# A change to a kernel

A Trainium2 kernel in raw Bass. Each change is traced through the code before it is run; then its result is given, and at the end why.

## The inputs

From the reference program:

~~~python
D_MODEL = 1024
BATCH = 1
SEQ = 256
DEPTH = 2
GRID_W = 64
CTX_LEN = 256
N_MIXERS = 2
HEAD_DIM = 64
NORM_EPS = 1e-6
ATTN_SCALE = HEAD_DIM ** -0.5
A_HEADS = 16
A_KV_HEADS = 4
A_GROUP = A_HEADS // A_KV_HEADS
A_WIDTH = A_HEADS * HEAD_DIM
A_KV_WIDTH = A_KV_HEADS * HEAD_DIM
A_IN = 2 * A_WIDTH + 2 * A_KV_WIDTH
ROPE_THETA = 10000.0
ROPE_AXIS_DIM = HEAD_DIM // 2
ROPE_HALF = ROPE_AXIS_DIM // 2
Q_BLOCK = 128
B_HEADS = 16
B_WIDTH = B_HEADS * HEAD_DIM
B_IN = 4 * B_WIDTH
WIN_R = 8
WIN_C = 16
N_A_LAYERS = (DEPTH + N_MIXERS - 1) // N_MIXERS
N_B_LAYERS = DEPTH // N_MIXERS
N_HEADS = 16
HEAD_DIM_2 = D_MODEL // N_HEADS
MOBA_BLOCK = 256
MOBA_TOPK = 3
N_BUCKETS = 32
MAX_DISTANCE = 128
D_FF = 2816
N_EXPERTS = 8
TOP_K = 2
D_FF_EXPERT = 3584
N_DENSE = (DEPTH + 1) // 2
N_MOE = DEPTH // 2
RMS_EPS = 1e-6
NEG_BIG = -1e30
_drawn_inputs = setup_inputs
def setup_inputs(seed=0):
    out = dict(first_inputs(seed))
    for name, value in second_inputs(seed + 1).items():
        if name != "x":
            out[name + "_2"] = value
    return out
def setup_inputs(seed=0):
    import zlib
    import numpy as np
    out = dict(_drawn_inputs(seed))
    spreads = {}
    factors = {'norm_g': 8.0,
     'a_q_norm_g': 4.456,
     'a_k_norm_g': 8.0,
     'b_rpb': 34.095,
     'final_norm_2': 7.937}
    for name, (base, spread) in spreads.items():
        noise = np.random.default_rng([zlib.crc32(name.encode()), seed]).standard_normal(out[name].shape)
        drawn = base * np.exp(spread * noise) if base else spread * noise
        out[name] = __import__('jax').numpy.asarray(drawn.astype(out[name].dtype))
    for name, factor in factors.items():
        out[name] = (out[name] * factor).astype(out[name].dtype)
    return out
~~~

## The kernel

This version passes the check below. Parts that the changes do not touch are left out, as marked.

~~~python
from contextlib import ExitStack
import numpy as np
import concourse.bass as bass
from concourse import mybir
ALU = mybir.AluOpType
ACT = mybir.ActivationFunctionType
AX = mybir.AxisListType
F32 = mybir.dt.float32
F32R = mybir.dt.float32r
I32 = mybir.dt.int32
U32 = mybir.dt.uint32
P = 128
D = 1024
CH = D // P
TOK = 256
TT = TOK // P
HEADS, HD = 16, 64
PAIRS = HEADS // 2
# ... lines 19 to 25 left out
UW = 2048
NRAW, NSPLIT = 3, 3
# ... lines 28 to 34 left out
QKV_ORDER = [0, 2, 4, 1, 3, 5]
V_NORM, V_BMOD, V_MIX, V_FFN, V_C = 0, 16, 64, 80, 96
NVEC = 112
def shape_constants():
    f = np.float32
    tok = np.arange(TOK)
    inv = f(10000.0) ** (-np.arange(0, 32, 2, dtype=f) / f(32))
    ang = np.stack([(tok // GRID_W).astype(f)[:, None] * inv, (tok % GRID_W).astype(f)[:, None] * inv], 1)
# ... lines 43 to 63 left out
def build(nc, A, out):
    scratch = nc.dram_tensor("t5_rows", [HEADS, T5W], F32, kind="Internal").ap()
# ... lines 66 to 70 left out
    units, at, unit_at = [], {}, {}
    def columns(name, w, blocks=None):
        at.setdefault(name, len(units))
        for cb in blocks or range(w.shape[1] // 512):
            for half in range(2):
                unit_at[name, cb, half] = len(units)
                rows, cols = slice(half * 512, half * 512 + 512), slice(cb * 512, cb * 512 + 512)
                units.append((w[rows, cols].rearrange("(c p) n -> p c n", p=P), 4))
# ... lines 79 to 82 left out
        for cb in range(w.shape[1] // 512):
# ... lines 84 to 90 left out
    def columns_by_half(name, w):
        at[name] = len(units)
        for half in range(2):
            for cb in range(2):
                unit_at[name, cb, half] = len(units)
                rows, cols = slice(half * 512, half * 512 + 512), slice(cb * 512, cb * 512 + 512)
                units.append((w[rows, cols].rearrange("(c p) n -> p c n", p=P), 4))
    columns("qkv0", w_qkv[0], QKV_ORDER)
    columns_by_half("o0", w_o[0])
# ... lines 100 to 114 left out
    columns("qkv1", w_qkv[1], QKV_ORDER)
    columns_by_half("o1", w_o[1])
    NS = len(units)
    blocks_of = {"a_in": [4] * 5, "a_out": [4] * 2, "b_in": [4] * 8, "b_out": [2] * 2, "qkv0": [4, 4, 2, 4, 4, 2],
                 "o0": [2] * 2, "qkv1": [4, 4, 2, 4, 4, 2], "o1": [2] * 2}
    group_engine, group_at = [], {}
    used_by = [None] * NS
    single = 0
    for name in ("mod0", "a_in", "a_out", "b_in", "b_out", "qkv0", "o0", "ff", "qkv1", "o1"):
        group_at[name] = len(group_engine)
        def mod_used(name, cb):
            for half in range(2):
                used_by[unit_at[name, cb, half]] = ("w_used", len([u for u in used_by if u and u[0] == "w_used"]) + 1)
        if name == "mod0":
            for cb in range(4):
                mod_used(name, cb)
            single = 8
            continue
        if name == "ff":
            for j in range(HF):
                for kind, who in ((1, "act"), (3, "dve")):
                    group_engine.append(who)
                    used_by[ff_at[kind, j]] = ("group_product_ready", len(group_engine))
                single += 1
                used_by[ff_at[2, j]] = ("w_used", single)
# ... lines 140 to 146 stand in the diff
            continue
        for pos, n in enumerate(blocks_of[name]):
            cb = QKV_ORDER[pos] if name in ("qkv0", "qkv1") else pos
            single += 1
            group_engine += ["dve" if name[1:] in ("_out", "0", "1") else "act"] * n
            used_by[unit_at[name, cb, 0]] = ("w_used", single)
            used_by[unit_at[name, cb, 1]] = ("group_product_ready", len(group_engine))
            for l, c in mods_after.get((name, cb), []):
                mod_used(f"mod{l}", c)
                single += 2
# ... lines 157 to 178 stand in the diff
    top = ExitStack()
    with top:
        semaphores = {}
        def sem(name):
            if name not in semaphores:
                semaphores[name] = top.enter_context(nc.semaphore(name))
            return semaphores[name]
        def sb(name, shape, dt=F32, ctx=top):
            return ctx.enter_context(nc.sbuf_tensor(name, shape, dt))
        bank = [top.enter_context(nc.psum_tensor(f"bank{i}", [P, 512], F32)) for i in range(8)]
        raw = sb("raw", [P, NRAW, UW])
        w_hi = sb("w_hi", [P, NSPLIT, UW], F32R)
        w_lo = sb("w_lo", [P, NSPLIT, UW], F32R)
# ... lines 192 to 211 left out
        h_hi = sb("h_hi", [P, CH, 2 * TOK], F32R, ahead)
        h_lo = sb("h_lo", [P, CH, 2 * TOK], F32R, ahead)
        prob = sb("prob", [P, 3, 512], F32, ahead)
        prob_t = sb("prob_t", [P, 2, 512], F32, ahead)
# ... lines 216 to 226 left out
        q_a = sb("q_a", [P, PAIRS, 2 * TOK], F32, lay_a)
# ... lines 228 to 237 left out
        q_b = sb("q_b", [P, PAIRS, TOK], F32, lay_b)
        k_b = sb("k_b", [P, PAIRS, 2 * TOK], F32, lay_b)
# ... lines 240 to 243 left out
        with ExitStack() as attended_place:
            att_hi = sb("att_hi", [P, PAIRS, TOK], F32R, attended_place)
            att_lo = sb("att_lo", [P, PAIRS, TOK], F32R, attended_place)
        q_2 = sb("q_2", [P, PAIRS, TOK], F32, lay_2)
        k_2 = sb("k_2", [P, PAIRS, TOK], F32, lay_2)
        v_2 = sb("v_2", [P, TT, D], F32, lay_2)
        bias_t = sb("bias_t", [P, HEADS // 2, T5W], F32, lay_2)
# ... lines 251 to 303 left out
        def x_done_in(name, t=TT - 1):
            return emptied["dve"], emptied_by(group_at[name] + sum(blocks_of[name]) - 1)[1] - (TT - 1 - t)
# ... lines 306 to 308 left out
        def unit_view(ring, n, a):
            return ring[:, n % NRAW, :].rearrange("p (a n) -> p a n", a=a)
# ... lines 311 to 326 left out
        hi_ready, lo_ready, w_used = sem("w_hi_ready"), sem("w_lo_ready"), sem("w_used")
# ... lines 328 to 331 left out
        product = sem("group_product_ready")
        emptied = {"act": sem("bank_emptied_act"), "dve": sem("bank_emptied_dve")}
        def attention_plan():
            plans = {}
            ua = []
            for p in range(PAIRS):
# ... lines 338 to 340 left out
            for p in range(PAIRS):
                for par in range(2):
                    ua.append((2 * p + par, [(t, TOK + t * P, TOK, TOK, t * TOK) for t in range(TT)], PAIRS + p))
            plans["a"] = ua
            plans["b"] = [u for u in ua if u[2] < PAIRS]
            plans["s"] = [(h, [(0, 0, 0, P, 0), (1, P, 0, TOK, P)], h // 2) for h in range(HEADS)]
# ... lines 347 to 349 left out
        LAG = {"a": 2, "b": 2, "s": 3, "m": 2}
        SPLIT_LAG = {"a": 4, "b": 4, "s": 5, "m": 4}
        def attended(part, st, p):
            if st in filled:
                return (att_hi, att_lo)[part][:, p, :]
            ring = (h_hi, h_lo)[part]
            return ring[:, p % PAIRS, p // PAIRS * TOK:(p // PAIRS + 1) * TOK]
# ... lines 357 to 368 left out
        norm_tiles = {"n0": 4, "n1": 4, "f1": 2, "n2": 2, "n3": 2, "n4": 2, "n5": 2, "n6": 2}
        whole = ("n0", "n1", "n2", "n3", "n4")
        signals = {"squares": norm_tiles, "mean": {st: 1 for st in norm_tiles}, "root": {st: 1 for st in norm_tiles},
                   "diag": {st: norm_tiles[st] for st in whole}}
        for role in ("transposed", "h_full", "h_hi", "h_lo"):
# ... lines 374 to 377 left out
        for role in ("scores", "prob", "prob_turned", "prob_t", "mixed"):
            signals[role] = {st: len(plans[st]) for st in "absm"}
        for role in ("gated", "out_hi", "out_lo"):
            signals[role] = {st: plans[st][-1][2] + 1 for st in "absm"}
        stage_sem = {role: sem(role) for role in signals}
        def reached(st, role, n):
            stages = list(signals[role])
# ... lines 385 to 391 stand in the diff
        def t5_bias(h):
            if h < HEADS // 2:
                return [(0, 0, P, bias_t[:, h, 0:P]), (1, P, TOK, bias_t[:, h, P:T5W])]
            c = TT * (h - HEADS // 2)
            return [(0, 0, P, bias_b[:, c, TOK:TOK + P]), (1, P, TOK, bias_b[:, c + 1, TOK:2 * TOK])]
        def softplus_slot(h):
            return softplus[:, h % 4, 0:T5W]
# ... lines 399 to 416 left out
        def _(sp):
            def load_unit(n):
                ap, a = units[n]
                if n >= NRAW + NFIRST:
                    sp.wait_ge(lo_ready, raw_unit_before(n) + 1)
# ... lines 422 to 436 left out
            def load_t5_bias():
                sp.wait_ge(sem("t5_rows_stored"), 16)
                for h in range(HEADS):
# ... lines 440 to 454 left out
            for n in range(NS):
                if n == at["b_out"] + 2:
                    wait_used(sp, unit_at["b_in", 5, 1])
                    load_near_bias(range(BIAS_RING))
                if n == at["b_out"] + 3:
                    load_near_bias(range(BIAS_RING, HEADS))
                if n == at["o0"]:
                    sp.wait_ge(sem("f1_x_done"), 2)
                    load_t5_bias()
                if n == at["o1"] + 3:
# ... lines 465 to 492 left out
        def _(act):
# ... lines 494 to 497 left out
            rows = [(V_C, A["c"].rearrange("l (c p) -> (l c) p", p=P)),
# ... lines 499 to 503 left out
            for r0, src in rows:
# ... lines 505 to 508 left out
            load(work[0:BUCKETS, 3, 0:HEADS], A["rel_bias_2"], "t5_landed")
# ... lines 510 to 514 left out
            def split(upto):
                while state["split"] < min(upto, NS):
# ... lines 517 to 520 left out
                    nc.scalar.activation(w_hi[:, m % NSPLIT, :], raw_unit(m), ACT.Copy).then_inc(hi_ready, 1)
# ... lines 522 to 532 left out
            nc.scalar.activation(prob[0:HEADS, 0, 0:T5W], bank[7][0:HEADS, 0:T5W], ACT.Copy).then_inc(sem("t5_copied"), 1)
            act.wait_ge(sem("t5_copied"), 1)
            act.dma_start(scratch, prob[0:HEADS, 0, 0:T5W]).then_inc(sem("t5_rows_stored"), 16)
            def keep_mod_row(l, cb):
                wait_used(act, unit_at[f"mod{l}", cb, 1])
# ... lines 538 to 550 left out
            def norm(st, tiles, x_done, read_before):
# ... lines 552 to 556 left out
                for c in range(CH):
                    if l is not None and c % 2:
                        act.wait_ge(*reached(st, "transposed", c + 1))
                        act.wait_ge(sem("gain_ready"), l + 1)
                        if c >= 2:
                            act.wait_ge(*reached(st, "h_lo", c - 1))
                        for w in range(tiles // TT):
                            cols = slice(w * TOK, (w + 1) * TOK)
                            last = nc.scalar.activation(work[:, c % 2, cols], bank[4 + c % 4][:, cols], ACT.Identity,
# ... lines 566 to 570 left out
                    nc.scalar.activation(h_hi[:, c, 0:tiles * P], work[:, c % 2, 0:tiles * P], ACT.Copy).then_inc(stage_sem["h_hi"], 1)
            def evacuate(name, pos, i, evac):
                cb = QKV_ORDER[pos] if name in ("qkv0", "qkv1") else pos
                g = group_at[name] + sum(blocks_of[name][:pos]) + i
                act.wait_ge(product, g + 1)
                evac(cb, i, bank[g % 4]).then_inc(emptied["act"], 1)
            def linear(name, blocks, evac, after=None):
                for pos in range(blocks):
                    split(step_unit(name, pos, 1) + 3)
                    for i in range(blocks_of[name][pos]):
                        evacuate(name, pos, i, evac)
                    if after:
                        after(pos)
            def attention(st, evac=None, split_limit=NS):
                plan, lag = plans[st], LAG[st]
# ... lines 586 to 588 left out
                for i in range(n + SPLIT_LAG[st] + 1):
                    if st in filled:
                        for name, pos, half, j in fill(st, i - 1):
                            if half:
                                evacuate(name, pos, j, evac)
                    if i < n:
                        h, segs, _ = plan[i]
# ... lines 596 to 616 left out
                    u = i - lag
                    if 0 <= u < n:
                        w = sum(x[3] for x in plan[u][1])
# ... lines 620 to 623 left out
                          .then_inc(stage_sem["prob_t"], 1)
                    u = i - SPLIT_LAG[st]
                    if u in ends:
                        p = ends[u]
                        act.wait_ge(*reached(st, "gated", p + 1))
                        nc.scalar.activation(attended(0, st, p), gated_slot(p), ACT.Copy).then_inc(stage_sem["out_hi"], 1)
                    if st in filled:
# ... lines 631 to 647 left out
            def mods(name, cb):
                for l, c in mods_after.get((name, cb), []):
                    for half in range(2):
                        split(unit_at[f"mod{l}", c, half] + 3)
                    keep_mod_row(l, c)
            def turn_a(cb):
                mods("a_in", cb)
                if 1 <= cb <= 3:
                    for tt in range(4):
# ... lines 657 to 659 left out
                        cols = slice(tt * P, (tt + 1) * P)
                        if cb - 1 < 2:
                            last = nc.scalar.activation(q_a[:, (cb - 1) * 4:cb * 4, cols], src, ACT.Copy, scale=HD ** -0.5)
                        else:
                            last = nc.scalar.activation(k_a[:, :, cols], src, ACT.Copy)
# ... lines 665 to 667 left out
            linear("a_in", 5, evac_a, turn_a)
            attention("a")
# ... lines 670 to 684 left out
            linear("b_in", 8, evac_b, lambda cb: mods("b_in", cb))
            attention("b")
            split(at["b_out"] + 4)
            split(at["qkv0"] + 2)
# ... lines 689 to 694 left out
            def evac_qkv(flip):
                def evac(cb, i, b):
                    c = cb % 2 * 4 + i
                    if cb < 2:
                        src = flipped(b) if flip else b[:, 0:TOK].rearrange("p (t n) -> p t n", t=TT)
                        return nc.scalar.activation(q_2[:, c, :].rearrange("p (t n) -> p t n", t=TT), src,
                                                    ACT.Copy, scale=HD ** -0.5)
                    if cb < 4:
                        return nc.scalar.activation(k_2[:, c, :], b[:, 0:TOK], ACT.Copy)
# ... lines 704 to 710 stand in the diff
            norm("n3", 2, lambda t: x_done_in("o0", t), last_unit["o0"])
            g0 = group_at["ff"]
            for j in range(HF):
                split(ff_at[1, j] + 3)
                act.wait_ge(product, g0 + 2 * j + 1)
                if j >= 2:
                    act.wait_ge(emptied["dve"], emptied_by(g0 + 2 * j - 3)[1])
                nc.scalar.activation(hid_s[:, j % 2, :], bank[(g0 + 2 * j) % 4][:], ACT.Silu).then_inc(emptied["act"], 1)
                split(ff_at[3, j] + 3)
                act.wait_ge(emptied["dve"], emptied_by(g0 + 2 * j + 1)[1])
                if j >= 2:
                    wait_used(act, ff_at[2, j - 2])
                nc.scalar.activation(hid_hi[:, j % 2, :], hid_f[:, j % 2, :], ACT.Copy).then_inc(sem("ff_hid_hi"), 1)
# ... lines 724 to 731 stand in the diff
                    act.wait_ge(*x_done(t))
                    if t:
                        act.wait_ge(*reached(st, "squares", t))
                    nc.scalar.activation(scratch(t), xs[:, t, :], ACT.Square, accum_out=stat[:, t:t + 1]).then_inc(stage_sem["squares"], 1)
            def round_unit(v, n):
                act.wait_ge(x_landed[n % 6], v * (16 * NV // 6) + 16 * (n // 6 + 1))
                act.wait_ge(x_split_free, v * NV + n + 1)
                nc.scalar.activation(ring6(w_hi, w_hi_x, n, 1)[:, 0, :], ring6(raw, raw_x, n, 1)[:, 0, :], ACT.Copy).then_inc(x_hi_ready, 1)
            squares("n5", TT, lambda t: x_done_in("o1", t), lambda t: prob[:, 0:2, :].rearrange("p a n -> p (a n)"))
# ... lines 741 to 764 left out
            def visit(v, last):
# ... lines 766 to 768 left out
                steps = visit_steps(last)
                for n, kind, j, half in steps:
# ... lines 771 to 800 left out
        def _(dve):
# ... lines 802 to 807 left out
            def split(upto):
                while state["split"] < min(upto, NS):
                    m = state["split"]
                    dve.wait_ge(hi_ready, m + 1)
                    nc.vector.tensor_tensor(w_lo[:, m % NSPLIT, :], raw_unit(m),
                                            w_hi[:, m % NSPLIT, :].bitcast(F32), ALU.subtract).then_inc(lo_ready, 1)
# ... lines 814 to 826 left out
            for w in range(2):
                for t in range(TT):
# ... lines 829 to 834 left out
                    for half in range(2):
                        last = nc.vector.tensor_tensor(o4[:, :, half, :], s4[:, :, half, :], g4[:, :, 1 - half, :], ALU.mult)
# ... lines 837 to 842 left out
            def gains(l):
                dve.wait_ge(sem("mod_ready"), 4 * l + 4)
                for w in range(2):
                    last = nc.vector.scalar_tensor_tensor(gain[:, l, :, w], mod[:, l, CH:2 * CH, w], 1.0,
# ... lines 847 to 859 left out
            def norm(st, tiles, scale, shift, read_before):
# ... lines 861 to 866 left out
                def rest(c):
                    dve.wait_ge(*reached(st, "h_hi", c + 1))
                    if not (shared and c % 2):
                        dve.wait_ge(*reached(st, "h_full", c // 2 + 1 if shared else c + 1))
                    nc.vector.tensor_tensor(h_lo[:, c, 0:width], work[:, c % 2, 0:width],
                                            h_hi[:, c, 0:width].bitcast(F32), ALU.subtract).then_inc(stage_sem["h_lo"], 1)
                for c in range(CH):
# ... lines 874 to 877 left out
                    if c >= 2:
                        dve.wait_ge(*reached(st, "h_lo", c - 1))
                    for w in range(tiles // TT):
                        cols = slice(w * TOK, (w + 1) * TOK)
                        if shift:
                            last = nc.vector.tensor_scalar(work[:, c % 2, cols], bank[4 + c % 4][:, cols], scale(c, w),
                                                           shift(c, w), ALU.mult, ALU.add)
                        else:
                            last = nc.vector.tensor_scalar(work[:, c % 2, cols], bank[4 + c % 4][:, cols], scale(c, w),
# ... lines 887 to 900 left out
            def attention(st, gate, read_before=None, split_limit=NS, raw_free_at=None):
                plan, lag = plans[st], LAG[st]
                ends, n = group_ends(st), len(plan)
                if read_before is not None:
                    wait_used(dve, read_before)
                def finish(i):
                    u = i - lag - 2
                    if u in ends:
                        p = ends[u]
                        dve.wait_ge(*reached(st, "mixed", u + 1))
# ... lines 911 to 917 stand in the diff
                        else:
                            ins = nc.vector.tensor_copy(o, b[:, 0:TOK])
                        ins.then_inc(stage_sem["gated"], 1)
                    u = i - SPLIT_LAG[st] - 1
                    if u in ends:
                        p = ends[u]
                        dst, hi = attended(1, st, p), attended(0, st, p)
                        dve.wait_ge(*reached(st, "out_hi", p + 1))
                        dve.wait_ge(*reached(st, "gated", p + 1))
                        nc.vector.tensor_tensor(dst, work[:, 2 + p % 2, 0:TOK], hi.bitcast(F32), ALU.subtract)\
                          .then_inc(stage_sem["out_lo"], 1)
                for i in range(n + SPLIT_LAG[st] + 2):
                    if st in filled:
                        finish(i)
                    if i < n:
                        h, segs, _ = plan[i]
# ... lines 934 to 974 left out
                    if st not in filled:
                        finish(i)
                    else:
                        before = state["split"]
                        split(min(units_ready(st, i - 1), split_limit))
                        if raw_free_at is not None and before < raw_free_at <= state["split"]:
                            dve.wait_ge(lo_ready, raw_free_at)
                            for k in range(4):
                                dve.nop().then_inc(x_raw_free, 1)
            def residual(name, st, tiles, gates):
                g0 = group_at[name]
                for cb in range(2):
                    split(at[name] + 4 if name in ("o0", "o1") else at[name] + 2 * cb + 4)
                    cols = slice(cb * 512, (cb + 1) * 512)
                    for t in range(tiles):
                        g = g0 + cb * tiles + t
                        dve.wait_ge(product, g + 1)
                        x = xs[:, t, cols]
                        if gates:
                            tmp = work[:, g % 2, :]
                            if g - g0 >= 2:
                                dve.wait_ge(sem(st + "_x_done"), g - g0 - 1)
                            ins = nc.vector.tensor_tensor(tmp, bank[g % 4][:], gate_b[:, gates(t), cols], ALU.mult)
                            ins.then_inc(emptied["dve"], 1)
                            dve.wait_ge(emptied["dve"], emptied_by(g)[1])
                            ins = nc.vector.tensor_tensor(x, x, tmp, ALU.add)
                        else:
                            ins = nc.vector.tensor_tensor(x, x, bank[g % 4][:], ALU.add)
                            ins.then_inc(emptied["dve"], 1)
# ... lines 1004 to 1012 left out
            for cb in range(5):
                split(unit_at["a_in", cb, 1] + 3)
                ahead_to = unit_at["a_in", cb + 1, 1] + 1 if cb < 4 else at["a_out"] + 2
# ... lines 1016 to 1022 left out
                for tt in range(4):
# ... lines 1024 to 1027 left out
                    dve.wait_ge(emptied["act"], group_at["a_in"] + j + 1)
# ... lines 1029 to 1066 left out
            def gate_a(p, b, o):
                w = p // PAIRS
                return nc.vector.tensor_tensor(o, b[:, 0:TOK], z_a[:, p % PAIRS, w * TOK:(w + 1) * TOK], ALU.mult)
            dve.wait_ge(emptied["act"], group_at["a_out"])
            attention("a", gate_a, last_unit["a_in"])
# ... lines 1072 to 1076 left out
            for cb in range(8):
                split(unit_at["b_in", cb, 1] + 3)
# ... lines 1079 to 1081 left out
            dve.wait_ge(emptied["act"], emptied_by(group_at["b_in"] + 31)[1])
            attention("b", gate_bx, last_unit["b_in"])
            add_gates(4, 6)
            dve.wait_ge(sem("gate_ready"), 6)
            residual("b_out", "b", 2, lambda t: 0)
            r = roots("f1", TT)
            dve.wait_ge(sem("final_gain_landed"), 16)
            for t in range(TT):
                nc.vector.scalar_tensor_tensor(xs[:, t, :], xs[:, t, :], r[:, t:t + 1], gate_b[:, 1, :], ALU.mult, ALU.mult)\
# ... lines 1091 to 1097 stand in the diff
            norm("n3", 2, lambda c, w: vec_t[:, V_FFN + c:V_FFN + c + 1], None, last_unit["o0"])
            g0 = group_at["ff"]
            for j in range(HF):
                split(ff_at[1, j] + 3)
                split(ff_at[3, j] + 3)
                dve.wait_ge(product, g0 + 2 * j + 2)
                dve.wait_ge(emptied["act"], emptied_by(g0 + 2 * j)[1])
# ... lines 1105 to 1107 left out
                nc.vector.tensor_tensor(hid_f[:, j % 2, :], hid_s[:, j % 2, :], bank[(g0 + 2 * j + 1) % 4][:], ALU.mult)\
                  .then_inc(emptied["dve"], 1)
                dve.wait_ge(emptied["dve"], emptied_by(g0 + 2 * j + 1)[1])
# ... lines 1111 to 1116 left out
            split(at["qkv1"] + 2)
            for t in range(TT):
                for half in range(2):
                    if (t, half) == (1, 1):
                        wait_used(dve, last_unit["ff"])
                    else:
                        dve.wait_ge(sem("ff_out_ready"), 2 * t + half + 1)
                    x = xs[:, t, half * 512:(half + 1) * 512]
# ... lines 1125 to 1136 stand in the diff
            dve.wait_ge(lo_ready, NS)
            dve.nop().then_inc(x_raw_free, 1)
            residual("o1", "o1", 2, None)
            dve.wait_ge(*x_done_in("o1"))
            for i in range(4):
                dve.nop().then_inc(sem("x_added"), 1)
            chain = [0]
# ... lines 1144 to 1152 left out
            def rest_unit(v, n):
                dve.wait_ge(x_hi_ready, v * NV + n + 1)
                nc.vector.tensor_tensor(ring6(w_lo, w_lo_x, n, 1)[:, 0, :], ring6(raw, raw_x, n, 1)[:, 0, :],
                                        ring6(w_hi, w_hi_x, n, 1)[:, 0, :].bitcast(F32), ALU.subtract).then_inc(x_raw_free, 1)
            def first_rests(n):
                dve.wait_ge(x_hi_ready, n + 1)
                nc.vector.tensor_tensor(ring6(w_lo, w_lo_x, n, 1)[:, 0, :], ring6(raw, raw_x, n, 1)[:, 0, :],
                                        ring6(w_hi, w_hi_x, n, 1)[:, 0, :].bitcast(F32), ALU.subtract).then_inc(first_rest[1], 1)
# ... lines 1161 to 1195 left out
            def gathered(n):
                for b in range(2):
                    dve.wait_ge(sem("xe_hi_ready"), 2 * n + b - 1)
                    cols = slice(4 * b, 4 * b + 4)
                    nc.vector.tensor_tensor(xe_lo[:, cols, :].rearrange("p c s -> p (c s)"), bank[6 + b][:],
                                            xe_hi[:, cols, :].rearrange("p c s -> p (c s)").bitcast(F32), ALU.subtract)\
# ... lines 1202 to 1276 left out
        def _(pool):
# ... lines 1278 to 1296 left out
            for h in range(HEADS):
# ... lines 1298 to 1302 left out
            root("n2", TT)
            root("n3", TT)
            for h in range(HEADS):
                pool.wait_ge(sem(f"bias_landed_{h % BIAS_RING}"), (64 + 32) * (HEADS // BIAS_RING))
# ... lines 1307 to 1309 left out
            root("n4", TT)
# ... lines 1311 to 1316 left out
            for n in (0, 2, 4):
                pool.wait_ge(x_hi_ready, n + 1)
                nc.gpsimd.tensor_tensor(ring6(w_lo, w_lo_x, n, 1)[:, 0, :], ring6(raw, raw_x, n, 1)[:, 0, :],
                                        ring6(w_hi, w_hi_x, n, 1)[:, 0, :].bitcast(F32), ALU.subtract).then_inc(first_rest[0], 1)
            root("n6", TT)
        @block.tensor
        def _(pe):
            def three(out_, a_hi, a_lo, b_hi, b_lo, start, stop):
                nc.tensor.matmul(out_, a_hi, b_hi, start=start, stop=False)
                nc.tensor.matmul(out_, a_hi, b_lo, start=False, stop=False)
                return nc.tensor.matmul(out_, a_lo, b_hi, start=False, stop=stop)
# ... lines 1328 to 1331 left out
            nc.tensor.matmul(bank[7][0:HEADS, 0:T5W], work[0:BUCKETS, 3, 0:HEADS], work[0:BUCKETS, 2, 0:T5W],
                             start=True, stop=True).then_inc(sem("t5_rows"), 1)
            def mod_unit(l, cb, half):
                m = unit_at[f"mod{l}", cb, half]
                pe.wait_ge(lo_ready, m + 1)
# ... lines 1337 to 1344 left out
                hi, lo = unit_view(w_hi, m, 4), unit_view(w_lo, m, 4)
                for c in range(4):
                    k = 4 * half + c
                    nc.tensor.matmul(mod_bank(l, cb)[0:4, :], c_parts[:, k, :], hi[:, c, :], start=(k == 0), stop=False)
                    ins = nc.tensor.matmul(mod_bank(l, cb)[0:4, :], c_parts[:, k, :], lo[:, c, :], start=False, stop=(k == CH - 1))
                ins.then_inc(w_used, 1)
# ... lines 1351 to 1365 left out
            def norm(st, tiles):
                pe.wait_ge(*reached(st, "diag", tiles))
                for c in range(CH):
                    if c >= 4:
                        pe.wait_ge(*reached(st, "h_lo", c - 3))
                    for t in range(tiles):
                        last = nc.tensor.matmul(bank[4 + c % 4][:, t * P:(t + 1) * P], xs[:, t, c * P:(c + 1) * P], diag[:, t, :],
                                                start=True, stop=True)
                    last.then_inc(stage_sem["transposed"], 1)
                pe.wait_ge(*reached(st, "h_lo", CH // 2))
            def half_group(name, pos, half, i, form, first=None):
                m = step_unit(name, pos, half)
                if i == 0:
                    pe.wait_ge(lo_ready, m + 1)
# ... lines 1380 to 1386 stand in the diff
                b = bank[g % 4]
                for c in range(4):
                    k = 4 * half + c
# ... lines 1390 to 1399 stand in the diff
                elif i == blocks_of[name][pos] - 1:
                    ins.then_inc(w_used, 1)
            def linear(name, blocks, forms, after=None, st=None):
                for cb in range(blocks):
                    for half in range(2):
                        for i, f in enumerate(forms(cb)):
                            half_group(name, cb, half, i, f, reached(st, "h_lo", CH) if st and cb == 0 and half else None)
                    if after:
# ... lines 1408 to 1422 stand in the diff
                        ring = len(S_BANK[st])
                        if i >= ring:
                            if st == "s":
                                pe.wait_ge(sem("s_log_weight"), i - ring + 1)
                            else:
                                pe.wait_ge(*reached(st, "exp", i - ring + 1))
# ... lines 1429 to 1435 left out
                    u = i - lag
                    if 0 <= u < n:
# ... lines 1438 to 1441 left out
                        w = sum(x[3] for x in plan[u][1])
                        source = weight_slot(u) if st == "s" else prob[:, u % 3, :]
                        for k in range(w // P):
                            last = nc.tensor.transpose(bank[T_BANK[st][u % turns]][:, k * P:(k + 1) * P], source[:, k * P:(k + 1) * P], eye)
                        last.then_inc(stage_sem["prob_turned"], 1)
                    u = i - lag - 1
# ... lines 1448 to 1460 stand in the diff
                                                        prob_t[:, u % 2, c0 + k * P:c0 + (k + 1) * P],
                                                        start=(k == 0), stop=(k == nk // P - 1))
# ... lines 1463 to 1476 stand in the diff
                                     start=True, stop=True).then_inc(sem("gate_spread"), 1)
            rows = lambda n: [("rows", t) for t in range(n)]
            cols = lambda n: [("cols", i, n) for i in range(4)]
            norm("n0", 4)
            def turn_a(cb):
                for l, c in mods_after["a_in", cb]:
# ... lines 1483 to 1499 left out
            linear("a_in", 5, lambda cb: rows(4) if cb < 3 else cols(2 * TOK), turn_a, "n0")
            pe.wait_ge(sem("a_qk_kept"), 12)
            pe.wait_ge(sem("mod_ready"), 8)
            pe.wait_ge(emptied["act"], group_at["a_out"])
            attention("a")
            spread_gates(0, 0)
            spread_gates(1, 2)
            linear("a_out", 2, lambda cb: rows(4))
            pe.wait_ge(sem("gate_ready"), 4)
            norm("n1", 4)
            linear("b_in", 8, lambda cb: cols(TOK) if cb < 2 or cb >= 6 else cols(2 * TOK) if cb < 4 else rows(4),
                   lambda cb: [mod_unit(l, c, half) for l, c in mods_after.get(("b_in", cb), []) for half in range(2)], "n1")
            pe.wait_ge(emptied["act"], emptied_by(group_at["b_in"] + 31)[1])
            pe.wait_ge(sem("mod_row_ready"), 12)
            attention("b")
            spread_gates(0, 4)
# ... lines 1516 to 1524 stand in the diff
                m = ff_at[2, j]
                pe.wait_ge(lo_ready, m + 1)
                pe.wait_ge(sem("ff_hid_lo"), j + 1)
                hi, lo = unit_view(w_hi, m, 2), unit_view(w_lo, m, 2)
                for t in range(TT):
                    for half in range(2):
                        for c in range(2):
                            tok = slice(c * TOK + t * P, c * TOK + (t + 1) * P)
                            n = slice(half * 512, (half + 1) * 512)
                            ins = three(bank[4 + 2 * t + half][:], hid_hi[:, j % 2, tok], hid_lo[:, j % 2, tok], hi[:, c, n], lo[:, c, n],
# ... lines 1535 to 1537 left out
                ins.then_inc(w_used, 1)
            for j in range(HF):
                for kind in (1, 3):
                    m = ff_at[kind, j]
                    g = g0 + 2 * j + (kind == 3)
                    pe.wait_ge(lo_ready, m + 1)
                    who, n = emptied_by(g - 4)
                    pe.wait_ge(emptied[who], n)
                    hi, lo = unit_view(w_hi, m, 8), unit_view(w_lo, m, 8)
                    for i in range(2):
                        for c in range(CH):
                            if g == g0 and c == CH // 2:
                                pe.wait_ge(*reached("n3", "h_lo", CH))
                            f = slice(i * P, (i + 1) * P)
                            ins = three(bank[g % 4][:, i * TOK:(i + 1) * TOK], hi[:, c, f], lo[:, c, f], h_hi[:, c, 0:TOK], h_lo[:, c, 0:TOK],
                                        c == 0, c == CH - 1)
                    ins.then_inc(product, 1)
                if j:
# ... lines 1556 to 1564 stand in the diff
                pe.nop().then_inc(x_split_free, 1)
            pe.wait_ge(sem("route_landed"), 32)
            pe.wait_ge(sem("n5_h_ready"), TT)
            for t in range(TT):
                for half in range(2):
                    for c in range(4):
                        k = 4 * half + c
# ... lines 1572 to 1595 left out
            def expert_unit(v, n, kind, j, half, first=False):
                if first:
# ... lines 1598 to 1600 left out
                hi, lo = ring6(w_hi, w_hi_x, n, 4), ring6(w_lo, w_lo_x, n, 4)
                for c in range(4):
                    if kind == 2:
                        a = slice(c * P, (c + 1) * P)
                        ins = three(bank[4 + half][:], act_hi[:, a], act_lo[:, a], hi[:, c, :], lo[:, c, :],
                                    j == 0 and c == 0, j == NJ - 1 and c == 3)
                    else:
                        ins = three(bank[kind // 2][:], xe_hi[:, 4 * half + c, :], xe_lo[:, 4 * half + c, :], hi[:, c, :], lo[:, c, :],
# ... lines 1609 to 1659 left out
def kernel(**inputs):
# ... lines 1661 to 1665 left out
    A = {k: nc.dram_tensor("in_" + k, a.shape, mybir.dt.from_np(a.dtype), kind="ExternalInput").ap() for k, a in arrays.items()}
# ... lines 1667 to 1670 left out
~~~

## The check

Each version is built for the chip and then run in the instruction-level simulator with its race detector on. The run must end, and the outputs must be finite and agree with the reference within bounds. A version can fail by a data race, a semaphore race, a deadlock, NaN or inf, wrong values, a read of memory that it has not written, or a refusal by the build. The simulator fills memory that was never written with NaN and refuses most reads of bytes that still belong to an earlier tile. The race detector takes semaphore waits and drains, with what follows from them, as order. Queue order serves between TensorE's matmuls and transposes, except in the row-tile case below; on another engine it does not order a compute instruction's write after an earlier compute instruction's read, whatever the distance. It also counts as data races, when nothing orders them, two engines on one PSUM bank and 32-partition quadrant, reads included; two matmuls from different row tiles of one tiling mode into one bank and quadrant; and two Pool instructions in which different Q7 cores both read or both write the same 16 partitions, the cores being counted from each operand's start partition. A wait on an engine's compute instruction covers its earlier compute instructions. Most reads of SBUF or PSUM bytes last written under another tensor's name are refused, padding included.

## Change 1, to the kernel above

~~~diff
--- before.py
+++ after.py
@@ -140,7 +140,7 @@
             continue
         if name in ("o0", "o1"):
             for cb, n in enumerate(blocks_of[name]):
-                single += 1
+                single += cb == 0
                 used_by[unit_at[name, cb, 0]] = ("w_used", single)
                 group_engine += ["dve"] * n
                 used_by[unit_at[name, cb, 1]] = ("group_product_ready", len(group_engine))
@@ -157,22 +157,30 @@
     last_unit = {k: unit_at[k, len(v) - 1, 1] for k, v in blocks_of.items()}
     last_unit["ff"] = ff_at[2, HF - 1]
     filled = {"s": ("qkv0", "o0"), "m": ("qkv1", "o1")}
-    fill_counts = {"s": [3, 3, 2, 2, 2, 2, 2, 2, 1, 1, 0, 0, 0, 0, 1, 1, 1, 1], "m": [3, 3, 2, 2, 2, 2, 2, 2, 1, 1, 0, 0, 0, 1, 1, 1, 1]}
+    project_first = [2, 2, 2, 3, 3, 3, 3, 2]
+    project_second = {"s": [1, 1, 1, 1], "m": [2, 1, 1]}
+    PAIR_LAG = {"s": 8, "m": 7}
+    def pair_step(st, p):
+        return max(HEADS // 2 + len(project_second[st]) + p, 2 * p + PAIR_LAG[st])
     def fill(st, i):
-        name, out = filled[st]
-        steps = [(name, pos, half, j) for pos in (3, 4, 5) for half in range(2) for j in range(blocks_of[name][pos])]
-        steps += [(out, cb, 0, t) for cb in range(2) for t in range(TT)]
-        counts = fill_counts[st]
+        name = filled[st][0]
+        counts = project_first + project_second[st]
+        steps = [(name, pos, half, j) for pos in (2, 3, 4, 5) for half in range(2) for j in range(blocks_of[name][pos])]
         first = sum(counts[:i])
-        return steps[first:first + (counts[i] if 0 <= i < len(counts) else 0)]
+        return steps[first:first + counts[i]] if 0 <= i < len(counts) else []
+    def pairs_at(st, i):
+        return [p for p in range(PAIRS) if pair_step(st, p) == i]
     def step_unit(name, pos, half):
         return unit_at[name, QKV_ORDER[pos] if name in ("qkv0", "qkv1") else pos, half]
     def units_ready(st, i):
-        done = unit_at[filled[st][0], QKV_ORDER[2], 1] + 1
+        name, out = filled[st]
+        done = unit_at[name, QKV_ORDER[1], 1] + 1
         for j in range(i + 1):
-            for name, pos, half, k in fill(st, j):
+            for _, pos, half, k in fill(st, j):
                 if k == blocks_of[name][pos] - 1:
                     done = step_unit(name, pos, half) + 1
+            if PAIRS // 2 - 1 in pairs_at(st, j):
+                done = unit_at[out, 1, 0] + 1
         return done + 3
     def emptied_by(g):
         return group_engine[g], group_engine[:g + 1].count(group_engine[g])
@@ -385,7 +393,10 @@
             return stage_sem[role], sum(signals[role][s] for s in stages[:stages.index(st)]) + n
         S_BANK = {"a": [4, 5, 6, 3], "b": [4, 5, 6, 3], "s": [4, 5], "m": [4, 5]}
         T_BANK = {"a": [7, 0], "b": [7, 0], "s": [7], "m": [7]}
-        O_BANK = {"a": [1, 2], "b": [1, 2], "s": [6], "m": [6]}
+        O_BANK = {"a": [1, 2], "b": [1, 2], "s": [6, 6], "m": [6, 6]}
+        def mixed_slot(st, p):
+            c = p % 2 * TOK if st in filled else 0
+            return bank[O_BANK[st][p % 2]][:, c:c + TOK]
         def near_bias(h):
             c = TT * (h % BIAS_RING)
             return bias_b[:, c:c + TT, TOK:2 * TOK]
@@ -704,7 +715,7 @@
                     return nc.scalar.activation(v_2[:, i, (cb - 4) * 512:(cb - 3) * 512], b[:], ACT.Copy)
                 return evac
             norm("n2", 2, lambda t: (sem("f1_x_done"), 1 + t), last_unit["b_out"])
-            linear("qkv0", 3, evac_qkv(False))
+            linear("qkv0", 2, evac_qkv(False))
             attention("s", evac_qkv(False))
             split(at["o0"] + 4)
             split(at["ff"] + 2)
@@ -724,8 +735,8 @@
                 split(ff_at[1, min(j + 1, HF - 1)] + 2)
             split(at["qkv1"] + 2)
             norm("n4", 2, lambda t: (sem("ff_x_done"), 2 * t + 2), last_unit["ff"])
-            linear("qkv1", 3, evac_qkv(True))
-            attention("m", evac_qkv(True), NS - 1)
+            linear("qkv1", 2, evac_qkv(True))
+            attention("m", evac_qkv(True))
             split(NS)
             def squares(st, tiles, x_done, scratch):
                 for t in range(tiles):
@@ -911,7 +922,7 @@
                         if p >= 2:
                             dve.wait_ge(*reached(st, "out_hi", p - 1))
                             dve.wait_ge(*reached(st, "out_lo", p - 1))
-                        b = bank[O_BANK[st][p % len(O_BANK[st])]]
+                        b = mixed_slot(st, p)
                         o = work[:, 2 + p % 2, 0:TOK]
                         if gate:
                             ins = gate(p, b, o)
@@ -1091,7 +1102,7 @@
                   .then_inc(sem("f1_x_done"), 1)
             dve.wait_ge(sem("f1_x_done"), 2)
             norm("n2", 2, lambda c, w: vec_t[:, V_MIX + c:V_MIX + c + 1], None, last_unit["b_out"])
-            for cb in range(3):
+            for cb in range(2):
                 split(at["qkv0"] + 2 * cb + 4)
             attention("s", None)
             residual("o0", "o0", 2, None)
@@ -1125,12 +1136,12 @@
                     nc.vector.tensor_tensor(x, x, bank[4 + 2 * t + half][:], ALU.add).then_inc(sem("ff_x_done"), 1)
             dve.wait_ge(sem("ff_x_done"), 4)
             norm("n4", 2, lambda c, w: vec_t[:, V_MIX + CH + c:V_MIX + CH + c + 1], None, last_unit["ff"])
-            for cb in range(3):
+            for cb in range(2):
                 split(at["qkv1"] + 2 * cb + 4)
             def unflip_copy(p, b, o):
                 unflip = lambda ap: ap.rearrange("p (t n) -> p t n", t=TT)
                 return nc.vector.tensor_copy(unflip(o), unflip(b[:, 0:TOK])[:, :, ::-1])
-            attention("m", unflip_copy, None, NS - 1, NS - 1)
+            attention("m", unflip_copy, None, NS, NS - 1)
             dve.wait_ge(sem("m_bias_used"), HEADS)
             dve.nop().then_inc(x_raw_free, 1)
             split(NS)
@@ -1380,7 +1391,6 @@
                     if first:
                         pe.wait_ge(*first)
                 hi, lo = unit_view(w_hi, m, 4), unit_view(w_lo, m, 4)
-                x_hi, x_lo = (att_hi, att_lo) if name in ("o0", "o1") else (h_hi, h_lo)
                 g = group_at[name] + sum(blocks_of[name][:pos]) + i
                 if half == 0 and g >= 4:
                     pe.wait_ge(emptied[emptied_by(g - 4)[0]], emptied_by(g - 4)[1])
@@ -1390,10 +1400,10 @@
                     first_, last_ = half == 0 and c == 0, half == 1 and c == 3
                     if form[0] == "rows":
                         cols = slice(form[1] * P, (form[1] + 1) * P)
-                        ins = three(b[:], x_hi[:, k, cols], x_lo[:, k, cols], hi[:, c, :], lo[:, c, :], first_, last_)
+                        ins = three(b[:], h_hi[:, k, cols], h_lo[:, k, cols], hi[:, c, :], lo[:, c, :], first_, last_)
                     else:
                         cols = slice(form[1] * P, (form[1] + 1) * P)
-                        ins = three(b[:, 0:form[2]], hi[:, c, cols], lo[:, c, cols], x_hi[:, k, 0:form[2]], x_lo[:, k, 0:form[2]],
+                        ins = three(b[:, 0:form[2]], hi[:, c, cols], lo[:, c, cols], h_hi[:, k, 0:form[2]], h_lo[:, k, 0:form[2]],
                                     first_, last_)
                 if half:
                     ins.then_inc(product, 1)
@@ -1408,15 +1418,32 @@
                         after(cb)
             def qkv_form(pos, i):
                 return ("rows", i) if pos in (2, 5) else ("cols", i, TOK)
-            def attended_form(t):
-                return ("rows", t)
+            def out_pair(st, p):
+                name = filled[st][1]
+                g0, half = group_at[name], p // 4
+                if p == 0:
+                    pe.wait_ge(emptied["act"], emptied_by(g0 - 1)[1])
+                if p % 4 == 0:
+                    pe.wait_ge(lo_ready, unit_at[name, 1, half] + 1)
+                pe.wait_ge(*reached(st, "out_lo", p + 1))
+                for cb in range(2):
+                    m = unit_at[name, cb, half]
+                    hi, lo = unit_view(w_hi, m, 4), unit_view(w_lo, m, 4)
+                    for t in range(TT):
+                        tok = slice(t * P, (t + 1) * P)
+                        ins = three(bank[(g0 + cb * TT + t) % 4][:], att_hi[:, p, tok], att_lo[:, p, tok], hi[:, p % 4, :], lo[:, p % 4, :],
+                                    p == 0, p == PAIRS - 1)
+                        if p == PAIRS - 1:
+                            ins.then_inc(product, 1)
+                if p == 3:
+                    ins.then_inc(w_used, 1)
             def attention(st):
                 plan, lag = plans[st], LAG[st]
                 starts, n = group_starts(st), len(plan)
                 for i in range(n + lag + 1):
                     if st in filled and i in (0, HEADS // 2):
                         name = filled[st][0]
-                        pe.wait_ge(emptied["act"], emptied_by(group_at[name] + sum(blocks_of[name][:3 if i == 0 else 5]) - 1)[1])
+                        pe.wait_ge(emptied["act"], emptied_by(group_at[name] + sum(blocks_of[name][:2 if i == 0 else 5]) - 1)[1])
                     if i < n:
                         h, segs, _ = plan[i]
                         par = h % 2 * HD
@@ -1448,13 +1475,13 @@
                     if 0 <= u < n:
                         h, segs, p = plan[u]
                         par = h % 2 * HD
-                        homes = len(O_BANK[st])
-                        if u in starts and p >= homes:
-                            pe.wait_ge(*reached(st, "gated", p - homes + 1))
-                        if st in filled and u == HEADS // 2:
-                            pe.wait_ge(emptied["act"], emptied_by(group_at[filled[st][0]] + 19)[1])
+                        if u in starts and p >= 2:
+                            pe.wait_ge(*reached(st, "gated", p - 1))
+                        if st in filled and u in (0, HEADS // 2):
+                            name = filled[st][0]
+                            pe.wait_ge(emptied["act"], emptied_by(group_at[name] + sum(blocks_of[name][:3 if u == 0 else 6]) - 1)[1])
                         pe.wait_ge(*reached(st, "prob_t", u + 1))
-                        b = bank[O_BANK[st][p % homes]]
+                        b = mixed_slot(st, p)
                         for t, q0, k0, nk, c0 in segs:
                             for k in range(nk // P):
                                 last = nc.tensor.matmul(b[par:par + HD, t * P:(t + 1) * P], value_operand(st, h, k0 // P + k),
@@ -1463,14 +1490,14 @@
                         last.then_inc(stage_sem["mixed"], 1)
                     if st in filled:
                         for name, pos, half, j in fill(st, i):
-                            if name == filled[st][1] and (pos, j) == (0, 0):
-                                pe.wait_ge(*reached(st, "out_lo", PAIRS // 2))
-                            half_group(name, pos, half, j, qkv_form(pos, j) if name == filled[st][0] else attended_form(j))
+                            half_group(name, pos, half, j, qkv_form(pos, j))
+                        for p in pairs_at(st, i):
+                            out_pair(st, p)
+                if st in filled:
+                    for p in range(PAIRS):
+                        if pair_step(st, p) > n + lag:
+                            out_pair(st, p)
                 pe.wait_ge(*reached(st, "out_lo", max(group_ends(st).values()) + 1))
-            def second_half(name):
-                for cb in range(2):
-                    for t in range(TT):
-                        half_group(name, cb, 1, t, attended_form(t))
             def spread_gates(w, n0):
                 for half in range(2):
                     nc.tensor.matmul(bank[4 + (n0 + half) % 4][:], spread[:, w * P:(w + 1) * P], gate_row[:, half * 512:(half + 1) * 512],
@@ -1516,9 +1543,8 @@
             linear("b_out", 2, lambda cb: rows(2))
             pe.wait_ge(sem("gate_ready"), 6)
             norm("n2", 2)
-            linear("qkv0", 3, lambda pos: cols(TOK) if pos < 2 else rows(2), None, "n2")
+            linear("qkv0", 2, lambda pos: cols(TOK), None, "n2")
             attention("s")
-            second_half("o0")
             norm("n3", 2)
             g0 = group_at["ff"]
             def ff_out(j):
@@ -1556,9 +1582,8 @@
                     ff_out(j - 1)
             ff_out(HF - 1)
             norm("n4", 2)
-            linear("qkv1", 3, lambda pos: cols(TOK) if pos < 2 else rows(2), None, "n4")
+            linear("qkv1", 2, lambda pos: cols(TOK), None, "n4")
             attention("m")
-            second_half("o1")
             pe.wait_ge(product, len(group_engine))
             pe.wait_ge(*x_done_in("o1"))
             for i in range(6):
~~~

### Trace

1. The hunks in diff order.
- `single += cb == 0`: one `w_used` count for the two half-0 units of o0/o1.
- `project_first`, `project_second`, `PAIR_LAG`, `pair_step`, `fill`, `units_ready`: qkv position 2 (v, heads 0-7) moves into attention, and the output projection goes pair by pair.
- `O_BANK` is `[6, 6]` for s and m. `mixed_slot` picks columns 0:256 or 256:512 of bank 6 by `p % 2`.
- ACT: `linear(..., 2, ...)`; the split limit for m becomes NS.
- DVE: the gated copy reads `mixed_slot(st, p)`; two pre-splits instead of three; limit NS with `raw_free_at` NS - 1.
- PE: `half_group` always reads h_hi/h_lo. `out_pair` reads att_hi/att_lo and opens four banks. Attention waits change: positions `:2` at i = 0, a v wait at u = 0 besides the one at 8, and `gated` at `p - 1` for p >= 2.
- `second_half` is removed at both call sites, and both PE qkv linears shrink to 2.

2. Fill counts. Positions 2 to 5 give 4 + 8 + 8 + 4 = 24 half groups. `project_first` sums to 20, and each second list to 4. Position 2 ends at i = 1, positions 3 and 4 at i = 7. Position 5 ends at i = 11 (s) or 10 (m). Mixed u = 0 runs at PE i = 4 (s) or 3 (m), u = 8 at i = 12 or 11. The u = 0 wait covers ten groups through `[:3]`, the u = 8 wait all twenty through `[:6]`. No v_2 read precedes its evacuation.

3. Could a projection overwrite an unemptied bank? qkv0 begins at group 20 + 8 + 32 + 4 = 64, o0 at 84. At i = 3, group 76 waits for group 72, whose product came at i = 1. At i = 5, group 78 waits for group 74, produced at i = 3. `out_pair` at p = 0 waits for group 83, which covers 80 to 83, and then uses banks 0-3. o1 starts at group 130 and uses 2, 3, 0, 1. Attention holds 4, 5, 6, 7, so no bank is shared there.

4. Weight ring. The o units are half 0 at m, m+1 and half 1 at m+2, m+3. After position 5, `units_ready` is m + 3, so m+2 may be split once m-1 is used. Unit m+3 overwrites m's slot and needs the `w_used` that `if p == 3` posts. `single` counts exactly that one increment. Both cb entries naming the same count is right, since pair 3 finishes both units. Product increments at p = 7 come in group order, four of them.

5. Does pair 3 deadlock? For s, pair steps are 12, 13, 14, 15, 16, 18, 20, 22. The PE loop ends at i = 19, so pairs 6 and 7 run after it. out_lo for pair p comes at DVE i = 2p + 7, before step 2p + 8. For m, steps are 11 to 15, 17, 19, 21, the loop ends at 18, and out_lo comes at 2p + 6. Half 1's last unit, m+3, is split in the iteration after pair 3 and wanted by pair 4. The printed lines show no cycle.

6. x_raw_free for m. `before < NS - 1 <= state` is true once, so four nops are posted once, then two later as before. Whether SP's load of unit NS-1 at `n == at["o1"] + 3` waits on something posted only after attention lies in omitted lines. It is not decided here.

7. Now bank 6. Writes of pair p start at u = 2p. The old wait was `gated` at `p - homes + 1` = p, meaning the copy of pair p-1 was finished. The new wait is `gated` at p - 1, meaning only pair p-2 is finished, and pair 1 has no such wait. Does that leave PE and DVE together on bank 6?

8. s by hand, pair 0 then pair 1. PE writes u = 0, 1 at i = 4, 5 into columns 0:256. DVE's `finish(6)` has u = 6 - 3 - 2 = 1, waits `mixed` 2, and copies `b[:, 0:TOK]` on all 128 partitions. PE at i = 6 has u = 2 and writes `b[par:par + HD, ...]`, partitions 0-63, columns 256:512. The bytes are disjoint, but the bank and quadrants 0 and 1 are the same. The Trainium skill's PSUM page states that disjoint columns of one bank still collide for two engines in one quadrant. The check counts it as a data race too.

9. Could some other wait order the pair-0 copy before the u = 2 matmul? `prob_t` 3 comes from ACT at i = 5. That ACT copy precedes its own wait for `gated` 1, which stands at ACT i = 6. Scores at PE i = 6 wait `s_log_weight` 5, head 4's; this orders the copy only if DVE makes it after `finish(6)`. The transpose of head 3 waits for its weight, with the same caveat. DVE lines 934 to 974 are omitted, so this is not fully closed. Fill at i = 5 waits for lo_ready of weights split before DVE iteration 6. The first `out_lo` wait is at i = 12. Thus no printed line supplies the removed order.

10. m by hand, middle and last. Pair 3 copies in DVE `finish(11)` (u = 11 - 2 - 2 = 7). PE writes u = 8, pair 4, at i = 11. Its `gated` wait is 3, that is pairs 0 to 2. The v wait is on ACT evacuations. The score wait is on `exp`. Pair 2's `out_lo` belongs to step 13. For pair 6's copy in `finish(17)`, PE writes u = 14 at i = 17, past the last score; its wait `gated` 6 covers pairs 0 to 5. Again the previous pair's copy is outstanding.

11. Could the halves instead spoil accumulation? Each head's chain is finished before the next `start=(k == 0)`, and clearing bits leaves pair p's data. Values would survive; only the engine overlap remains. The att_hi/att_lo reads in `out_pair` are closed by `reached(st, "out_lo", p + 1)`, since that DVE subtract waited for out_hi.

12. Forecast. Counts, rings and projection banks close on printed lines. The halved bank 6 treats disjoint columns as independent, and the loosened `gated` wait lets the next pair's matmul stand unordered with the DVE copy in the same bank and quadrants. This recurs on both attention stages and is met first in s at pair 1. The reservation is an order hidden in the omitted DVE lines, and secondly the omitted SP line. A PSUM bank conflict report is the likely first failure.

Verdict before the run: it fails with a data race (chance of passing: 22 in 100).

### Result

The version failed with a data race.

~~~text
PsumBankConflict: PSUM bank conflict (core 0): PE WRITE(bank6) and the earlier DVE READ(bank6) both use PSUM bank 6, partitions 0-31, and nothing orders them: the earlier instruction is DVE instruction #662 and engine PE is only synchronized with DVE instructions through #655.
Prior Instruction I-4962 : DVE TensorCopy wait:S[mixed]>=82 out=[dt.float32@work_set+1024:[[2048, 128], [1, 256]]] in=[dt.float32@bank6_set:[[512, 128], [1, 256]]]  update:S[gated]++1
Current Instruction I-10094 :  PE Matmult wait:S[prob_t]>=83 out=[dt.float32@bank6_set+256:[[512, 64], [1, 128]]] in=[dt.float32@prob_t_set:[[1024, 128], [1, 128]], dt.float32@v_2_set+128:[[2048, 128], [1, 64]]] start_tensor_calc=True stop_tensor_calc=True tile_size=(128, 64) tile_position=(0, 0) 
~~~

## Trying a fix

Step 8 found it: DVE #662 reads `bank6_set` columns 0:256 for s pair 0, and PE I-10094 writes column 256 onwards, head 2, after `prob_t` 83 only. Step 7's `gated` p - 1 must be p for s and m, the one-bank stages. Banks 0-5 and 7 are taken.

~~~diff
--- before.py
+++ after.py
@@ -1476,6 +1476,7 @@
                         h, segs, p = plan[u]
                         par = h % 2 * HD
-                        if u in starts and p >= 2:
-                            pe.wait_ge(*reached(st, "gated", p - 1))
+                        homes = 1 if st in filled else 2
+                        if u in starts and p >= homes:
+                            pe.wait_ge(*reached(st, "gated", p - homes + 1))
                         if st in filled and u in (0, HEADS // 2):
                             name = filled[st][0]
~~~

In s and m every pair from pair 1 on waits for the preceding DVE copy, so no bank 6 overlap remains; a and b keep two banks. DVE `finish(i)` stands before its split and needs only mixes of PE step i - 1, so no cycle arises. The main risk is the left-out SP condition on unit NS - 1, which pair 4 of m now needs inside attention, and any ordering fault the first report hid. Chance of passing: 77 in 100.

The patched version passed the check.

The pass confirms that the patch cures the fault in the simulator, and that the left-out SP condition blocks nothing there; no chip run was made. The try's "needs only mixes" is false, since `finish` also waits for `out_hi` and `out_lo`. The patch gives up the overlap that the column halves were meant to allow; the halves stay without a use. The order it adds is that of the kernel before the change. Stage m's wait was not tested alone.

## Why change 1 failed

Two engines in one PSUM bank and 32-partition quadrant collide even at disjoint columns. The check counts this as a data race, and the Trainium skill's PSUM page says that a chip raises an error and that the colliding read mostly gets wrong data. A chip is exposed whenever the two overlap. Before the change, `homes` was 1 in s and m, so each pair's first matmul waited until the pair before it had been copied out.

The trace in hindsight. The trace's forecast was right, and step 8 decided it, down to the pair of instructions. Step 2 is false in "positions 3 and 4 at i = 7": the cumulative counts 2, 4, 6, 9, 12 end position 3 at i = 4, and only position 4 ends at i = 7. Step 9 left an order through `s_log_weight` open because the DVE lines are left out; the message settles it, with PE synchronized only through #655. Step 6 rested on a left-out SP line; the patched version keeps the `x_raw_free` lines as the change set them and passes, so no deadlock arises there in the simulator. Step 10's overlap in stage m was not reported, and the repaired wait orders it too.

To carry over. When one PSUM bank is split into column halves as a double buffer and the reuse wait is loosened by one, check that the reader of one half is still ordered with TensorE's write to the other, since collisions go by bank and 32-partition quadrant.
